# A change to a kernel

A Trainium2 kernel in Tile. Each change is traced through the code before it is run; then its result is given, and at the end why.

## The inputs

From the reference program:

~~~python
D_MODEL = 1024
BATCH = 1
SEQ = 512
DEPTH = 2
CHUNK = 64
N_A = max(1, DEPTH // 2)
N_B = DEPTH - N_A
GDN_HEADS = 8
GDN_HEAD_DIM = 128
GDN_WIDTH = GDN_HEADS * GDN_HEAD_DIM
CONV_WIDTH = 4
SB_HEADS = 16
SB_HEAD_DIM = 64
SB_WIDTH = SB_HEADS * SB_HEAD_DIM
Q_BLOCK = 128
EPS = 1e-6
DEPTH_2 = 1
ATT_HEADS = 16
ATT_KV_HEADS = 2
ATT_HEAD_DIM = 64
WINDOW = 128
ROPE_DIM = ATT_HEAD_DIM // 4
ROPE_THETA = 500000.0
ML_HEADS = 8
ML_QK_DIM = 64
ML_V_DIM = 128
ML_CHUNK = 64
GATE_CAP = 15.0
PEER_HEADS = 8
PEER_KEY_DIM = 128
N_KEYS = 128
N_EXPERTS = N_KEYS * N_KEYS
PEER_TOPK = 16
PEER_TOKEN_BLOCK = 128
ATT_Q_W = ATT_HEADS * ATT_HEAD_DIM
ATT_KV_W = ATT_KV_HEADS * ATT_HEAD_DIM
ML_QK_W = ML_HEADS * ML_QK_DIM
ML_V_W = ML_HEADS * ML_V_DIM
IN_SPLITS = (ATT_Q_W, ATT_KV_W, ATT_KV_W, ML_QK_W, ML_QK_W, ML_V_W, ML_HEADS, ML_HEADS, ML_V_W, D_MODEL, D_MODEL)
IN_WIDTH = ATT_Q_W + 2 * ATT_KV_W + 2 * ML_QK_W + 2 * ML_V_W + 2 * ML_HEADS + 2 * D_MODEL
def setup_inputs(seed=0):
    out = dict(first_inputs(seed))
    for name, value in second_inputs(seed + 1).items():
        if name != "x":
            out[name + "_2"] = value
    return out
def setup_inputs(seed=0):
    import zlib
    import numpy as np
    out = dict(_drawn_inputs(seed))
    spreads = {}
    factors = {'norm_g': 3.134,
     'o_gain_a': 4.105,
     'kv_norm_g': 5.047,
     'b_ada_kv': 3.674,
     'k_gain': 8.0,
     'q_gain_b': 8.0,
     'ml_i_bias_2': 64.0,
     'q_norm_gain_2': 37.782,
     'k_norm_gain_2': 33.661,
     'attn_sinks_2': 64.0,
     'ml_out_norm_gain_2': 30.4,
     'norm1_gain_2': 2.878,
     'norm2_gain_2': 8.0}
    for name, (base, spread) in spreads.items():
        noise = np.random.default_rng([zlib.crc32(name.encode()), seed]).standard_normal(out[name].shape)
        drawn = base * np.exp(spread * noise) if base else spread * noise
        out[name] = __import__('jax').numpy.asarray(drawn.astype(out[name].dtype))
    for name, factor in factors.items():
        out[name] = (out[name] * factor).astype(out[name].dtype)
    return out
~~~

## The kernel

This version passes the check below. Parts that the changes do not touch are left out, as marked.

~~~python
import math
from contextlib import ExitStack
import numpy as np
import concourse.bass as bass
import concourse.tile as tile
from concourse import mybir
from concourse._compat import with_exitstack
F32 = mybir.dt.float32
F32R = mybir.dt.float32r
I32 = mybir.dt.int32
U32 = mybir.dt.uint32
BF16 = mybir.dt.bfloat16
# ... lines 13 to 15 left out
P = 128
T = 512
D = 1024
KC = D // P
NT = T // P
EPS = 1e-6
NEG = -float(2.0 ** 100)
CONST = {n: i for i, n in enumerate((
    "id", "one", "bd", "nui", "sbm", "dcm", "str", "lv0", "lv1", "lv2", "lv3", "lv4", "lv5", "lv0t",
    "wp", "wc", "sel"))}
class Net:
    def __init__(self, ctx, tc, a, dump=None):
# ... lines 28 to 31 left out
        self.ps = ctx.enter_context(tc.tile_pool(name="ps", bufs=2, space=bass.MemoryType.PSUM))
# ... lines 33 to 40 left out
    def ring(self, blocks, raw, split, part=KC):
# ... lines 42 to 45 left out
        self.ws = self.wstack.enter_context(self.tc.tile_pool(name=f"ws{self.uid}", bufs=split, side="right"))
    def pj(self):
        if self.spare:
            tag = self.spare.pop(0)
            if tag != "pj":
                return self.pg(tag)
        self.uid += 1
        return self.ps.tile([P, 512], F32, tag="pj", name=f"pj{self.uid}")
    def psum(self, stack, **bufs):
        self.uid += 1
        self.pp = stack.enter_context(self.tc.tile_pool(name=f"pp{self.uid}", bufs=1, space=bass.MemoryType.PSUM))
        self.pbufs = bufs
        self.tag = next(iter(bufs))
    def pg(self, tag=None):
        self.uid += 1
        tag = tag or self.tag
        return self.pp.tile([P, 512], F32, tag=tag, name=f"{tag}{self.uid}", bufs=self.pbufs[tag])
# ... lines 63 to 74 left out
    def split(self, h, l, src, ea=None, eb=None):
        nc = self.nc
        if ea is None:
            nc.scalar.activation(h, src, AF.Copy)
        else:
            ea.tensor_copy(h, src)
        return (eb or nc.vector).tensor_tensor(l, src, h.bitcast(F32), op=ALU.subtract)
    def mm3(self, out, lh, ll, rh, rl, start, stop):
        mm = self.nc.tensor.matmul
        mm(out, lh, rh, start=start, stop=False)
        mm(out, lh, rl, start=False, stop=False)
        mm(out, ll, rh, start=False, stop=stop)
    def colsum(self, out, sq, n, first=True, last=True):
        for i in range(NT):
            self.nc.tensor.matmul(out[:, i:i + 1], sq[:, i * P:(i + 1) * P], self.ones[:, :1], start=first and i == 0,
                                  stop=last, skip_group_check=True)
    def rsqrt(self, pool, src, shape, scale, name, bufs=None):
        nc = self.nc
        n = math.prod(shape)
        v = pool.tile([P, n], F32, tag=f"rv{n}", name=f"rv_{name}", **({} if bufs is None else {"bufs": bufs}))
# ... lines 95 to 97 left out
    def rows_of(self, cols, psum=None):
        p = self.pg(psum)
# ... lines 100 to 102 left out
    def setup(self):
        nc, a, const = self.nc, self.a, self.const
        self.cols = const.tile([P, a["cols"].shape[1]], F32, name="cols")
# ... lines 106 to 127 left out
    def ada(self, pool, w, j, bias, out, off=False):
# ... lines 129 to 134 left out
        def two():
# ... lines 136 to 138 left out
        return two
    def rstd(self, pool, xT, name, psum=None):
# ... lines 141 to 148 left out
        return self.rows_of(v, psum)
# ... lines 150 to 162 left out
    def modnorm_block(self, pool, xT, r, scale, shift, H, L, name, k, tag="n", bufs=None):
        nc = self.nc
        n = pool.tile([P, T], F32, tag=tag, name=f"n_{name}{k}", **({} if bufs is None else {"bufs": bufs}))
# ... lines 166 to 170 left out
        self.split(H[:, k], L[:, k], n, eb=nc.gpsimd if k % 2 else nc.vector)
    def wtile(self, w, j0, n=2, ks=slice(0, KC)):
# ... lines 173 to 175 left out
        for j in range(n):
            raw = self.wr.tile([P, KC, P], F32, tag="raw", name=f"wr{self.uid}_{j}")
# ... lines 178 to 180 left out
        def at(k):
            f = k // self.part
            if f not in parts:
                fs = slice(max(f * self.part, ks.start), min((f + 1) * self.part, ks.stop))
                wh = self.ws.tile([P, self.blocks, self.part, P], F32R, tag="wh", name=f"wh{self.uid}")
                wl = self.ws.tile([P, self.blocks, self.part, P], F32R, tag="wl", name=f"wl{self.uid}")
                o = slice(fs.start - f * self.part, fs.stop - f * self.part)
                for j, raw in enumerate(raws):
                    self.split(wh[:, j, o], wl[:, j, o], raw[:, fs], eb=nc.gpsimd if self.uid % 9 else nc.vector)
# ... lines 190 to 193 left out
    def proj_T(self, w, j0, nblk, act, cb, ks=slice(0, KC)):
# ... lines 195 to 207 left out
    def proj_tok(self, w, j0, nblk, act, cb):
        H, L = act
        for g in range(0, nblk, 2):
            n = min(2, nblk - g)
            at = self.wtile(w, j0 + g, n)
            for i2 in range(0, NT, 2):
                p = self.pj()[:, :2 * n * P].rearrange("p (i c) -> p i c", i=2)
                for i in range(2):
                    tt = slice((i2 + i) * P, (i2 + i + 1) * P)
                    for k in range(KC):
                        self.mm3(p[:, i].rearrange("p (j c) -> p j c", j=n), H[:, k, tt], L[:, k, tt], *at(k), k == 0, k == KC - 1)
                cb(g, n, i2, p)
    def proj_small(self, w16, act, cb):
        H, L = act
        p = self.pg()
        for i in range(NT):
            for k in range(KC):
                self.mm3(p[:, i * 16:(i + 1) * 16], H[:, k, i * P:(i + 1) * P], L[:, k, i * P:(i + 1) * P],
                         w16[0][:, k], w16[1][:, k], k == 0, k == KC - 1)
        cb(p[:, :NT * 16].rearrange("p (i c) -> p i c", i=NT))
    def residual(self, w, act, gate, x_in, x_out, scratch=None, parts=(slice(0, KC),)):
        nc = self.nc
        held = {}
        def cb(j, p, first, last):
            src = x_in(j) if first else held.pop(j)
            out = x_out[:, j] if last else src
            if gate is None:
                nc.vector.tensor_tensor(out, src, p, op=ALU.add)
            else:
                nc.vector.scalar_tensor_tensor(out, p, gate[:, j:j + 1], src, op0=ALU.mult, op1=ALU.add)
            held[j] = out
            if last:
                held["sq"] = self.square(out, src if scratch is None else scratch(j), held.get("sq"), nc.vector)
        for ks in parts:
            self.proj_T(w, 0, KC, act, lambda j, p: cb(j, p, ks is parts[0], ks is parts[-1]), ks=ks)
        self.uid += 1
        self.rms = self.mean([held["sq"]], f"x{self.uid}")
COLS = {}
def _layout_cols(widths):
    o = 0
    for name, w in widths:
        COLS[name] = (o, w)
        o += w
    return o
_layout_cols([("norm_g", 16), ("b_ada", 48), ("kv_norm_g", 8), ("b_ada_kv", 16),
              ("conv_w", 96), ("o_gain", 1), ("k_gain", 1), ("q_gain", 1),
              ("norm1", 8), ("qn", 64), ("kn", 64), ("ml_gain", 8), ("norm2", 8),
              ("alog", 1), ("dtb", 1), ("mib", 1), ("mfb", 1), ("sink", 16), ("invf", 8)])
class Gdn(Net):
# ... lines 257 to 267 stand in the diff
        self.mods = self.const.tile([P, 64], F32, name="mods")
        m = lambda o, n=8: self.mods[:, o:o + n]
        self.mod0, self.mod1, self.modk = m(0, 24), m(24, 24), m(48, 16)
        with ExitStack() as st:
            self.ring(1, self.RAW, self.SB_, self.PART)
            self.psum(st, n=2, v0=1, v1=1, s0=1, s1=1)
            hp = st.enter_context(tc.tile_pool(name="g_h", bufs=1))
            rw = st.enter_context(tc.tile_pool(name="g_rows", bufs=1))
            ap = st.enter_context(tc.tile_pool(name="g_ada", bufs=2))
            ac = st.enter_context(tc.tile_pool(name="g_adac", bufs=1))
            hH = hp.tile([P, KC, T], F32R, tag="hH", name="hH")
            hL = hp.tile([P, KC, T], F32R, tag="hL", name="hL")
            act = (hH, hL)
            w = a["w_in_a"]
            rts = ExitStack()
            rt = rts.enter_context(tc.tile_pool(name="g_rt", bufs=1))
            with tc.tile_pool(name="g_t", bufs=2) as tmp, tc.tile_pool(name="g_ada0", bufs=self.A0) as ap0:
                xT = self.xtile("x0")
                self.ada_setup(ac, ap)
                for k in range(KC):
                    (nc.sync if k % 2 else nc.scalar).dma_start(xT[:, k], a["xT"][k * P:(k + 1) * P, :])
                first = {cb: (p, tmp.tile([P, KC, P], F32, name=f"w0_{cb}", bufs=1)) for cb, p in zip(
                    self.FIRST, (self.pj(), self.pj(), self.pg("s0"), self.pg("v0"), self.pg("v1")))}
                w16 = [tmp.tile([P, KC, 40], dt, name=f"w16{n}", bufs=1) for n, dt in (("", F32), ("h", F32R), ("l", F32R))]
                r = self.rstd(tmp, xT, "l0", psum="n")
                pba = self.pg("s1")
                sc = rw.tile([P, KC], F32, name="sc0")
                parts = {}
                for k in range(KC):
                    if k % 2 == 0:
                        for cb, (p, raw) in first.items():
                            nc.sync.dma_start(raw[:, k:k + 2], w[cb][:, k:k + 2])
                        if k == 0:
                            nc.sync.dma_start(w16[0], a["w16_a"])
                            self.split(w16[1], w16[2], w16[0])
                    for j in (8 + k, k):
                        self.ada(ap0, a["w_ada"][0], j, self.col("b_ada", j, 1), self.mod0[:, j:j + 1], j in self.OFF)()
                    nc.vector.scalar_tensor_tensor(sc[:, k:k + 1], self.mod0[:, 8 + k:9 + k], 1.0, self.col("norm_g", k, 1),
                                                   op0=ALU.add, op1=ALU.mult)
                    self.modnorm_block(tmp, xT, r, sc, self.mod0[:, :8], hH, hL, "l0", k)
                    for cb, (p, raw) in first.items():
                        if k % 2 == 0:
                            parts[cb] = [tmp.tile([P, 2, P], F32R, tag=f"w0{s}", name=f"w0{s}{cb}_{k}", bufs=self.WB) for s in "hl"]
                            self.split(*parts[cb], raw[:, k:k + 2], eb=nc.gpsimd)
# ... lines 312 to 314 left out
                first = {cb: p for cb, (p, _) in first.items()}
            self.spare = self.SPARE_0.split()
# ... lines 317 to 323 left out
            nc.scalar.activation(nea, self.col("alog")[:8], AF.Exp)
            nc.scalar.activation(t1, pa, AF.Abs, bias=dtb)
            nc.scalar.activation(t1, t1, AF.Exp, scale=-1.0)
# ... lines 327 to 333 left out
            nc.scalar.activation(t2, G, AF.Exp)
# ... lines 335 to 337 left out
            nc.scalar.activation(kd, kd, AF.Exp)
# ... lines 339 to 341 left out
            pc = self.pg("n")
# ... lines 343 to 349 left out
            self.split(rr[0:8], rr[32:40], G)
            self.split(rr[64:72], rr[96:104], beta)
            rts.close()
            self.hs = st.enter_context(tc.tile_pool(name="g_hs", bufs=1))
            hd = st.enter_context(tc.tile_pool(name="g_hd", bufs=1))
# ... lines 355 to 379 left out
            came = [self.ada(ap, *late.pop(0)) for _ in range(2)]
# ... lines 381 to 392 left out
            def project(h):
                for cb in range(h, 32, 8):
                    done = (lambda j, p: conv(cb, p)) if cb < 24 else lambda j, p: silu_z(h, p)
                    if cb in first:
                        done(0, first[cb])
# ... lines 398 to 412 left out
            for k in range(KC):
                self.split(oH[:, k], oL[:, k], oT[:, k])
# ... lines 415 to 420 left out
            class Out:
                def __getitem__(_, at):
# ... lines 423 to 429 left out
    def rep(self, j, rr):
        p = self.pg()
        self.nc.tensor.matmul(p, self.selr[:, j:j + 1].to_broadcast([P, P]), rr, start=True, stop=True)
        return p
    def gdn_head(self, hd, h, q, k, v, z, gcol, rows, oT):
        nc = self.nc
        dcm, strm, lvs, lv0t = self.masks
        mm = nc.tensor.matmul
        self.tag = "n"
        new = lambda tag, shape, bufs=1: hd.tile([P] + shape, F32, tag=tag, name=f"{tag}{h}", bufs=bufs)
        late = lambda tag, shape, bufs=1: self.hs.tile([P] + shape, F32, tag=tag, name=f"{tag}{h}", bufs=bufs)
# ... lines 441 to 443 left out
        ss = new("kss", [NT], 2)
        sq = new("sq", [T], 2)
        pk = self.pg()
        for i in range(NT):
            nc.tensor.transpose(pk[:, i * P:(i + 1) * P], k[:, i * P:(i + 1) * P], self.ident)
        for i in range(NT):
            tt = slice(i * P, (i + 1) * P)
# ... lines 451 to 455 left out
        kw, kd, vb = new("kw", [NT, P], 2), late("kd", [NT, P], 2), new("vb", [NT, P], 2)
# ... lines 457 to 459 left out
        kb = new("kb", [T])
        nc.vector.tensor_tensor(kb, k, self.rows_of(bk), op=ALU.mult)
        sq = new("sq", [T], 2)
        nc.scalar.activation(sq, q, AF.Square)
        p = self.pg()
# ... lines 465 to 468 left out
        eg = new("eg", [T])
        nc.scalar.activation(eg, pG, AF.Exp)
        A, B = late("A", [NT, P], 3), new("B", [NT, P], 2)
# ... lines 472 to 474 left out
        nc.scalar.activation(A, A, AF.Exp)
        nc.gpsimd.tensor_tensor(B, A, strm.unsqueeze(1).to_broadcast([P, NT, P]), op=ALU.mult)
        for i2 in range(0, NT, 2):
            p = self.pg().rearrange("p (i a c) -> p i a c", i=2, a=2)
            for i in range(2):
                tt = slice((i2 + i) * P, (i2 + i + 1) * P)
                for j, x in enumerate((kb, q)):
                    mm(p[:, i, j], k[:, tt], x[:, tt], start=True, stop=True)
# ... lines 483 to 490 left out
        p = self.pg()
# ... lines 492 to 495 left out
        p = self.pg()
        for i in range(NT):
            nc.tensor.transpose(p[:, i * P:(i + 1) * P], B[:, i], self.ident)
        Ls = new("Ls", [NT, P], 2)
# ... lines 500 to 502 left out
        X, XT = new(f"X{v}", [NT, P], 2), new(f"XT{v}", [NT, P])
# ... lines 504 to 507 left out
        for lv in range(1, 6):
            Lm = new(f"Lm{v}", [NT, P])
            nc.gpsimd.tensor_tensor(Lm, Ls, bc(lvs[lv]), op=ALU.mult)
            if lv > 1:
                pW = self.pg()
                for i in range(NT):
                    nc.tensor.transpose(pW[:, i * P:(i + 1) * P], X[:, i], self.ident)
                XT = new(f"XT{v}", [NT, P])
                nc.scalar.copy(XT, v4(pW))
            pY = self.pg()
            for i in range(NT):
                mm(pY[:, i * P:(i + 1) * P], Lm[:, i], X[:, i], start=True, stop=True)
            Y = new(f"Y{v}", [NT, P])
            nc.scalar.copy(Y, v4(pY))
            pZ = self.pg()
            for i in range(NT):
                mm(pZ[:, i * P:(i + 1) * P], XT[:, i], Y[:, i], start=True, stop=True)
            X2 = new(f"X{v}", [NT, P], 2)
# ... lines 526 to 528 left out
        p = self.pg()
        for i in range(NT):
            mm(p[:, i * P:(i + 1) * P], X[:, i], vb[:, i], start=True, stop=True)
        nc.scalar.copy(u, v4(p))
        p = self.pg()
        for i in range(NT):
            mm(p[:, i * P:(i + 1) * P], kw[:, i], X[:, i], start=True, stop=True)
# ... lines 536 to 539 left out
        ps = self.pg(f"s{h % 2}")
        S = None
        for c in range(T // 64):
            i, b = divmod(c, 2)
            pr, qr = slice(b * 64, b * 64 + 64), slice(64 - b * 64, 128 - b * 64)
            R, pS = ps[:, b * 256:b * 256 + P], ps[:, b * 256 + P:b * 256 + 256]
            if S is not None:
                mm(R, WQ[:, i, b].rearrange("p a c -> p (a c)"), S, start=True, stop=True, skip_group_check=True)
                nc.vector.tensor_tensor(u[pr, i], u[pr, i], R[pr], op=ALU.subtract)
                nc.scalar.copy(o[pr, i], R[qr])
            if c < T // 64 - 1:
                mm(pS, kd[pr, i], u[pr, i], start=True, stop=True, skip_group_check=True)
                S2 = late(f"S{h % 2}", [P], 2)
                if S is None:
                    nc.vector.tensor_copy(S2, pS)
                else:
                    nc.vector.scalar_tensor_tensor(S2, S, gl[:, c:c + 1], pS, op0=ALU.mult, op1=ALU.add)
                S = S2
        for i in range(NT):
            mm(ps[:, i * P:(i + 1) * P], A[:, i], u[:, i], start=True, stop=True, skip_group_check=True)
# ... lines 560 to 563 left out
        for _ in range(2):
            nc.vector.tensor_tensor(ss, ss, rq, op=ALU.mult)
        r = self.rsqrt(self.hs, ss, [NT], 1.0 / 128, f"o{h}", bufs=2)
        nc.vector.tensor_tensor(r, r, rq, op=ALU.mult)
        nc.gpsimd.tensor_tensor(o, o, r.unsqueeze(2).to_broadcast([P, NT, P]), op=ALU.mult)
        for i in range(NT):
            nc.tensor.transpose(ps[:, i * P:(i + 1) * P], o[:, i], self.ident)
        self.aside(nc.vector.scalar_tensor_tensor(oT[:, h], ps, self.ogh, z, op0=ALU.mult, op1=ALU.mult))
DH_SCALE = float(128 ** -0.5)
class Sb(Gdn):
    def headnorm(self, pool, name, gain, out, after=None, swap=None):
        nc = self.nc
        xs = {}
        def cb(g, n, i2, p):
            w = 2 * n
            x = pool.tile([P, T], F32, tag="nsq", name=f"nsq_{name}{g}_{i2}", bufs=3)[:, :w * 128]
            x = x.rearrange("p (i a b) -> p i a b", i=2, b=64)
            pv = p.rearrange("p i (a b) -> p i a b", b=64)
            nc.scalar.activation(x, pv, AF.Square)
            ss = pool.tile([P, 2, w], F32, tag=f"nss{w}", name=f"nss_{name}{g}_{i2}")
            nc.vector.tensor_reduce(ss, x, axis=AX.X, op=ALU.add)
            r = self.rsqrt(pool, ss.rearrange("p i a -> p (i a)"), [2 * w], 1.0 / 64, f"{name}{g}_{i2}")
            r = r.rearrange("p (i a) -> p i a", i=2).unsqueeze(3).to_broadcast([P, 2, w, 64])
            nc.vector.tensor_tensor(x, pv, r, op=ALU.mult)
            if after is not None:
                after(x, i2)
            xs[i2] = x
            if i2 < NT - 2:
                return
            for j in range(n):
                for which in (0, 1)[:1 if swap is None else 2]:
                    pT = self.pg(self.TT)
                    for t2 in range(0, NT, 2):
                        src = xs[t2][:, :, 2 * j:2 * j + 2]
                        if which:
                            sw = pool.tile([P, 2, 2, 64], F32, tag="nsw", name=f"nsw_{name}{g}_{t2}")
                            for e in range(2):
                                nc.gpsimd.tensor_copy(sw[:, :, e], src[:, :, 1 - e])
                            src = sw
                        for i in range(2):
                            t0 = (t2 + i) * P
                            nc.tensor.transpose(pT[:, t0:t0 + P], src[:, i].rearrange("p a b -> p (a b)"), self.ident)
                    nc.scalar.activation(swap if which else out(g + j), pT, AF.Copy, scale=gain)
        return cb
    def sb(self, x1):
        nc, tc, a = self.nc, self.tc, self.a
        with ExitStack() as st:
            self.ring(2, self.R1, *self.S1)
            self.psum(st, **({"l": 5, "x": 1} if self.LT else {"l": 4, "x": 1, "t": 1}))
            self.TT = "l" if self.LT else "t"
            hp = st.enter_context(tc.tile_pool(name="s_h", bufs=1))
            kv = st.enter_context(tc.tile_pool(name="s_kv", bufs=1))
            wk = st.enter_context(tc.tile_pool(name="s_wk", bufs=2))
            big = lambda tag, name: hp.tile([P, KC, T], F32R, tag=tag, name=name)
            kH, kL, hH, hL = big("kH", "kH"), big("kL", "kL"), big("hH1", "hH1"), big("hL1", "hL1")
            idr, sbm, nui = self.load_const(kv, ("id", "sbm", "nui"), F32R)
            nones = kv.tile([P, P], F32R, name="nones")
            nc.vector.tensor_scalar(nones, self.ones, -1.0, None, op0=ALU.mult)
            r = self.rstd(wk, x1, "l1")
            tc.keep_in_program_order(nc.scalar.preload_act_table_set("natural_log_exp_and_others"))
            sk, sc = kv.tile([P, KC], F32, name="sck"), kv.tile([P, KC], F32, name="sc1")
            nc.vector.scalar_tensor_tensor(sk, self.modk[:, 8:16], 1.0, self.col("kv_norm_g"), op0=ALU.add, op1=ALU.mult)
            nc.vector.scalar_tensor_tensor(sc, self.mod1[:, 8:16], 1.0, self.col("norm_g", 8, 8), op0=ALU.add, op1=ALU.mult)
            qg = kv.tile([P, 1], F32, name="qg8")
            nc.vector.tensor_scalar(qg, self.col("q_gain"), 0.125, None, op0=ALU.mult)
            self.spare = self.SPARE_SB.split()
            self.modnorm(wk, x1, r, sk, self.modk[:, :8], kH, kL, "lk", "q1", 4)
            self.modnorm(wk, x1, r, sc, self.mod1[:, :8], hH, hL, "l1", "q1", 4)
            kT = kv.tile([P, KC, T], F32, name="kT")
            v = kv.tile([P, NT, D], F32, name="v")
            self.proj_tok(a["w_kv"], 0, 8, (kH, kL), self.headnorm(wk, "k", self.col("k_gain"), lambda j: kT[:, j]))
            self.proj_tok(a["w_kv"], 8, 8, (kH, kL),
                          lambda g, n, i, p: nc.scalar.copy(v[:, i:i + 2, g * P:(g + n) * P], p))
            oH, oL = big("kH", "oH1"), big("kL", "oL1")
            z = {}
            def silu_z(j, p):
                t = z[j] = wk.tile([P, T], F32, tag="z1", name=f"z1_{j}", bufs=3)
                nc.vector.tensor_scalar(t, p, -80.0, None, op0=ALU.max)
                nc.scalar.activation(t, t, AF.Exp, scale=-1.0)
                nc.scalar.activation(t, t, AF.Ln, bias=1.0)
                nc.scalar.activation(t, t, AF.Exp, scale=-1.0)
                nc.vector.tensor_tensor(t, t, p, op=ALU.mult)
            q = {}
            def query(j):
                q[j] = wk.tile([P, T], F32, tag="q1", name=f"q1_{j}", bufs=4)
                return q[j]
            for j2 in range(0, 8, 2):
                self.proj_tok(a["w_in_b"], j2, 2, (hH, hL), self.headnorm(wk, f"q{j2}", qg, lambda j: query(j2 + j)))
# ... lines 652 to 703 stand in the diff
    GA, GM = (0, 0, 0, 8), (0, 0, 0, 8)
    def rope_tables(self, pool):
        nc = self.nc
        n = NT * 8
        pi = pool.tile([P, NT], I32, name="pos_i")
        nc.sync.dma_start(pi, self.a["pos"])
        pf = pool.tile([P, NT], F32, name="pos_f")
        nc.vector.tensor_copy(pf, pi)
        ang = pool.tile([P, NT, 8], F32, name="ang")
        nc.vector.tensor_tensor(ang, pf.unsqueeze(2).to_broadcast([P, NT, 8]),
                                self.col("invf").unsqueeze(1).to_broadcast([P, NT, 8]), op=ALU.mult)
        out = []
        for quarter in (0.25, 0.0):
            k = pool.tile([P, NT, 8], F32, name=f"turns{int(quarter * 4)}")
            r = pool.tile([P, NT, 8], F32, name=f"rope{int(quarter * 4)}")
            nc.vector.tensor_scalar(k, ang, 1.0 / (2 * math.pi), quarter, op0=ALU.mult, op1=ALU.add)
            nc.vector.tensor_scalar(k, k, ROUND, None, op0=ALU.add)
            nc.vector.tensor_scalar(k, k, ROUND, None, op0=ALU.subtract)
            if quarter:
                nc.vector.tensor_scalar(k, k, quarter, None, op0=ALU.subtract)
            src = ang
            for c in (TWO_PI_1, TWO_PI_2, TWO_PI_3):
                nc.vector.scalar_tensor_tensor(r, k, -c, src, op0=ALU.mult, op1=ALU.add)
                src = r
            nc.vector.tensor_scalar(r, r, 3.1415925, -3.1415925, op0=ALU.min, op1=ALU.max)
            nc.scalar.activation(r, r, AF.Sin)
            out.append(r)
        return out
    def rope(self, pool, cos, sin, gain, w):
        nc = self.nc
        def after(x, i2):
            g = gain.unsqueeze(1).unsqueeze(1).to_broadcast([P, 2, w, 64])
            nc.gpsimd.tensor_tensor(x, x, g, op=ALU.mult)
            c = cos[:, i2:i2 + 2].unsqueeze(2).to_broadcast([P, 2, w, 8])
            s = sin[:, i2:i2 + 2].unsqueeze(2).to_broadcast([P, 2, w, 8])
            t = pool.tile([P, 4, 2, w, 8], F32, tag=f"rope{w}", name="rope_t")
            x1, x2 = x[:, :, :, 0:8], x[:, :, :, 8:16]
            for k, (u, v) in enumerate(((x1, c), (x2, s), (x2, c), (x1, s))):
                nc.vector.tensor_tensor(t[:, k], u, v, op=ALU.mult)
            nc.vector.tensor_tensor(x1, t[:, 0], t[:, 1], op=ALU.subtract)
            nc.vector.tensor_tensor(x2, t[:, 2], t[:, 3], op=ALU.add)
        return after
    def window_pair(self, wk, j, qT, kTx, v, wmask, idr, aH, aL):
        nc = self.nc
        mm = nc.tensor.matmul
        kv = j // 4
        po = self.pg("x")
        sink = self.col("sink", 2 * j, 2).unsqueeze(1).to_broadcast([P, 2, 2])
        for t2 in range(0, NT, 2):
            small = lambda n: wk.tile([P, 2, 2], F32, tag=n, name=f"{n}{j}_{t2}", bufs=3)
            mx, den, sm = small("mx"), small("den"), small("sm")
            lg = []
            for e in range(2):
                L = self.pg("l").rearrange("p (i s) -> p i s", i=2)
                lg.append(L)
                pr = slice(e * 64, e * 64 + 64)
                for i in range(2):
                    tb = t2 + i
                    n = P if tb == 0 else 2 * P
                    mm(L[:, i], idr, wmask[tb > 0], start=True, stop=False)
                    mm(L[:, i, 2 * P - n:], qT[pr, tb * P:(tb + 1) * P], kTx[e == kv][pr, (tb + 1) * P - n:(tb + 1) * P],
# ... lines 765 to 769 left out
            nc.scalar.activation(den, den, AF.Exp)
            Pm = [wk.tile([P, 2, 2 * P], F32, tag="Pm", name=f"Pm{j}_{t2}_{e}", bufs=4) for e in range(2)]
            for e in range(2):
                for i in range(2):
                    nc.scalar.activation(Pm[e][:, i], lg[e][:, i], AF.Exp, bias=mx[:, i, e:e + 1], accum_out=sm[:, i, e:e + 1])
            nc.vector.tensor_tensor(den, den, sm, op=ALU.add)
            nc.vector.reciprocal(den, den)
            for e in range(2):
                pr = slice(e * 64, e * 64 + 64)
                pT = self.pg("pt")
# ... lines 780 to 787 left out
                PT = wk.tile([P, 4, P], F32, tag="PT", name=f"PT{j}_{e}_{t2}")
# ... lines 789 to 791 left out
                for i in range(2):
                    tb = t2 + i
                    n = min(tb + 1, 2)
                    for b in range(n):
                        mm(po[pr, tb * P:(tb + 1) * P], v[:, tb + 1 - n + b, kv * 64:kv * 64 + 64], PT[:, k],
                           start=b == 0, stop=b == n - 1)
                        k += 1
        self.split(aH[:, j], aL[:, j], po)
    def gate_rows(self, rows, rw, tmp, act):
# ... lines 801 to 803 left out
        self.split(w16[1], w16[2], w16[0])
        p = self.pg()
# ... lines 806 to 810 left out
        row = lambda n, w=T: rest.pop() if w == T else rt.tile([8, w], F32, name=f"m_{n}")
# ... lines 812 to 818 left out
        nc.scalar.activation(t, f, AF.Abs)
        nc.scalar.activation(t, t, AF.Exp, scale=-1.0)
# ... lines 821 to 843 left out
        nc.scalar.activation(wi, wi, AF.Exp)
        nc.vector.tensor_tensor(ch(ws), ch(av), bc(ml), op=ALU.subtract)
        nc.scalar.activation(ws, ws, AF.Exp)
        nc.vector.tensor_tensor(b, b, M, op=ALU.add)
        nc.scalar.activation(b, b, AF.Exp, scale=-2.0)
        nc.vector.tensor_scalar(M, M, -1.0, None, op0=ALU.mult)
        pc = self.pg()
# ... lines 851 to 858 left out
        self.split(rr[0:8], rr[32:40], M)
        self.split(rr[64:72], rr[96:104], wi)
# ... lines 861 to 864 left out
    def mlstm_pair(self, wk, j, qT, kT, mv, gcol, rr, selp, dcm, mo, hH, hL):
        nc = self.nc
        mm = nc.tensor.matmul
        v4 = lambda t: t.rearrange("p (i c) -> p i c", i=NT)
        new = lambda tag, shape, bufs=2: wk.tile([P] + shape, F32, tag=tag, name=f"{tag}_{j}", bufs=bufs)
        p = self.pg()
        mm(p, selp[:, j].rearrange("p e c -> p (e c)"), rr, start=True, stop=True)
        qd = new("mqd", [2, T])
        for e in range(2):
            pr = slice(e * 64, e * 64 + 64)
            nc.gpsimd.memset(qd[64 - e * 64:128 - e * 64, e], 0.0)
            nc.vector.tensor_tensor(qd[pr, e], qT[pr], p[pr], op=ALU.mult)
        dc = new("mdc", [8])
        nc.vector.tensor_copy(dc, p.rearrange("p (n c) -> p n c", c=64)[:, :, 63])
        p = self.pg()
        for i in range(NT):
            nc.tensor.transpose(p[:, i * P:(i + 1) * P], kT[:, i * P:(i + 1) * P], self.ident)
        kw = new("mkw", [NT, 2, 64])
# ... lines 883 to 885 left out
        for e in range(2):
            h = 2 * j + e
            pr = slice(e * 64, e * 64 + 64)
            pm = self.rep(h, rr)
            W = new("mW", [NT, P])
# ... lines 891 to 893 left out
            nc.scalar.activation(W, W, AF.Exp)
            p = self.pg()
            for i in range(NT):
                mm(p[:, i * P:(i + 1) * P], kT[pr, i * P:(i + 1) * P], qT[pr, i * P:(i + 1) * P], start=True, stop=True)
            PT[e] = new("mPT", [NT, P], 3)
            nc.vector.tensor_tensor(PT[e], v4(p), W, op=ALU.mult)
        num = [self.pg("num")[:, :3 * (P + 1)].rearrange("p (g c) -> p g c", c=P + 1) for _ in range(3)]
        at = lambda i, e: num[(2 * i + e) // 3][:, (2 * i + e) % 3]
        C = None
        for c in range(T // 64):
            i, b = divmod(c, 2)
            sr = slice(b * 64, b * 64 + 64)
            ct = slice(c * 64, c * 64 + 64)
            for e in range(2):
                if b == 0:
                    mm(at(i, e), PT[e][:, i], mv[:, i, e], start=(2 * i + e) % 3 == 0, stop=True, skip_group_check=True)
                if C is not None:
                    mm(at(i, e)[sr], qd[:, e, ct], C, start=False, stop=True, skip_group_check=True)
            if c < T // 64 - 1:
                pC = self.pg("pc")[:, :P + 1]
                for e in range(2):
                    mm(pC[e * 64:e * 64 + 64], kw[sr, i, e], mv[sr, i, e], start=True, stop=True)
                C2 = new("mC", [P + 1], 3)
# ... lines 917 to 921 left out
        d2, ss = new("md2", [NT, 2]), new("mss", [NT, 2])
        o = new("mo_t", [2 * NT, P], 1)
# ... lines 924 to 938 left out
        for e in range(2):
            p = self.pg()
            for i in range(NT):
                nc.tensor.transpose(p[:, i * P:(i + 1) * P], o[:, 2 * i + e], self.ident)
            x = new("msq", [T])
            nc.vector.scalar_tensor_tensor(x, p, self.mlgh[:, 2 * j + e:2 * j + e + 1], mo(2 * j + e), op0=ALU.mult, op1=ALU.mult)
            self.split(hH[:, 2 * j + e], hL[:, 2 * j + e], x)
    def second(self, x):
        nc, tc, a = self.nc, self.tc, self.a
        w = a["w_in"]
        with ExitStack() as st:
            hp = st.enter_context(tc.tile_pool(name="c_h", bufs=1))
            ct = st.enter_context(tc.tile_pool(name="c_c", bufs=1))
# ... lines 952 to 957 left out
            rw = st.enter_context(tc.tile_pool(name="m_rw", bufs=1))
            self.ring(2, 2, *self.S2)
            qk = st.enter_context(tc.tile_pool(name="m_qk", bufs=2))
# ... lines 961 to 967 left out
            with ExitStack() as s1:
                self.TT = "t"
                self.psum(s1, l=3, x=1, t=1, pt=1)
                wk = s1.enter_context(tc.tile_pool(name="c_wk", bufs=2))
                c1 = s1.enter_context(tc.tile_pool(name="c_c1", bufs=1))
                idr, wp, wc = self.load_const(c1, ("id", "wp", "wc"), F32R)
                wmask = c1.tile([P, 2, 2 * P], F32R, name="wmask")
# ... lines 975 to 979 left out
                cos, sin = self.rope_tables(c1)
                r = self.rstd(wk, x, "l2")
                self.spare = self.SPARE_2.split()
                self.modnorm(wk, x, r, self.col("norm1"), None, hH, hL, "l2", "qT", 4)
                kT, kTs = c1.tile([P, T], F32, name="kT2"), c1.tile([P, T], F32, name="kTs2")
                v = c1.tile([P, NT, P], F32, name="v2")
                knorm = self.headnorm(wk, "ak", 1.0, lambda j: kT, self.rope(wk, cos, sin, self.col("kn"), 2), kTs)
# ... lines 987 to 991 left out
                def query(j):
                    q[j] = wk.tile([P, T], F32, tag="qT", name=f"qT{j}", bufs=4)
                    return q[j]
                def gates(c0, out, todo, n):
# ... lines 996 to 999 left out
                    if n:
                        j0 = todo[0]
                        self.proj_T(w, c0 + j0, n, act, lambda j, p: gate(j0 + j, p))
                        del todo[:n]
                todo = list(range(KC))
                for j2 in range(0, 8, 2):
                    self.proj_tok(w, j2, 2, act, self.headnorm(wk, f"aq{j2}", 0.125, lambda j: query(j2 + j),
                                                               self.rope(wk, cos, sin, self.col("qn"), 4)))
                    for j in (j2, j2 + 1):
                        self.window_pair(wk, j, q[j], {True: kT, False: kTs}, v, wmask, idr, aH, aL)
                    if j2 == 2:
                        gcol, rr, selp = self.gate_rows(mix, rw, c1, act)
# ... lines 1012 to 1014 left out
            with ExitStack() as s2:
                self.psum(s2, w=2, num=3, pc=1)
                self.mlgh = rw.tile([P, 8], F32, name="mlgh")
                nc.vector.tensor_scalar(self.mlgh, self.col("ml_gain"), 0.5, None, op0=ALU.mult)
                wk = s2.enter_context(tc.tile_pool(name="m_wk", bufs=2))
# ... lines 1020 to 1050 left out
            for k in range(KC):
                self.split(xH[:, k], xL[:, k], mix[:, k])
# ... lines 1053 to 1055 left out
class Peer(Second):
    NH, K = 8, 16
# ... lines 1058 to 1065 left out
    def peer(self, x, out, dense, sparse):
        nc, tc, a = self.nc, self.tc, self.a
        NH, K = self.NH, self.K
        ND = len(dense)
        N = ND * P
        with ExitStack() as st:
            self.ring(2, 3, *self.S3)
            c = st.enter_context(tc.tile_pool(name="p_c", bufs=1))
            dram = st.enter_context(tc.tile_pool(name="p_dram", bufs=1, space=bass.MemoryType.DRAM))
            s1 = ExitStack()
            self.psum(s1, s=2, m=3, c=1)
# ... lines 1077 to 1089 left out
            self.gp = st.enter_context(tc.tile_pool(name="p_g", bufs=self.LAG + 2))
            qT = s1.enter_context(tc.tile_pool(name="p_q", bufs=1)).tile([P, NH, T], F32, name="pqT")
            with tc.tile_pool(name="p_t", bufs=2) as tmp:
                r = self.rstd(tmp, x, "l3")
                self.spare = self.SPARE_P.split()
                for k in range(KC):
                    n = tmp.tile([P, T], F32, tag="n", name=f"n_l3{k}")
                    nc.vector.scalar_tensor_tensor(n, x[:, k], self.col("norm2", k, 1), r, op0=ALU.mult, op1=ALU.mult)
                    self.split(nH[:, k], nL[:, k], n, eb=nc.gpsimd if k % 2 else nc.vector)
                    for i in sparse:
                        p = self.pg("m")
# ... lines 1101 to 1104 left out
                self.proj_T(a["peer_w_query"], 0, 8, (nH, nL), lambda j, p: nc.scalar.copy(qT[:, j], p))
            self.wstack.close()
            self.raw = st.enter_context(tc.tile_pool(name="p_raw", bufs=3, side="right"))
            self.tab = st.enter_context(tc.tile_pool(name="p_tab", bufs=2, side="right"))
            self.ww = st.enter_context(tc.tile_pool(name="p_w", bufs=3, side="right"))
            self.act = nH[:, :, dense[0] * P:dense[0] * P + N], nL[:, :, dense[0] * P:dense[0] * P + N]
            wk = s1.enter_context(tc.tile_pool(name="p_wk", bufs=1))
# ... lines 1112 to 1131 left out
            for i in sparse:
                gate, d1, d2 = self.peer_pick(wk, i, qT, keys, small)
# ... lines 1134 to 1141 left out
            for i in dense:
                self.rate = self.SLOW
                gate, d1, d2 = self.peer_pick(wk, i, qT, keys, small)
# ... lines 1145 to 1148 left out
            self.psum(st, acc=6)
            self.combine(st, x, dense, G, out, wait)
# ... lines 1151 to 1158 left out
    def peer_pick(self, wk, i, qT, keys, small):
        nc = self.nc
        NH, K = self.NH, self.K
        new = lambda tag, shape, dt=F32, bufs=1: wk.tile([P] + shape, dt, tag=tag, name=f"{tag}_{i}", bufs=bufs)
        ts, ti = new("ts", [NH, 2, K], bufs=2), new("ti", [NH, 2, K], U32)
        for h4 in range(0, NH, 4):
            for p in range(2):
                pr = slice(p * 64, p * 64 + 64)
                ps = self.pg("s")
                for h in range(4):
                    nc.tensor.matmul(ps[:, h * P:(h + 1) * P], qT[pr, h4 + h, i * P:(i + 1) * P], keys[pr, h4 + h], start=True, stop=True)
                sc = wk.tile([P, 4, P], F32, tag="sc", name=f"sc{i}_{h4}_{p}", bufs=2)
                nc.scalar.copy(sc, ps.rearrange("p (h c) -> p h c", h=4))
                self.fill(self.PICK / 16)
                for h in range(4):
                    self.top16(wk, ts[:, h4 + h, p], ti[:, h4 + h, p], sc[:, h], P, f"a{i}_{h4 + h}_{p}")
        NC = 4 * K + 12 * 4
        cand = new("cand", [NH, NC])
# ... lines 1177 to 1180 left out
        best, pos = new("best", [NH, K]), new("pos", [NH, K], U32)
        for h in range(NH):
            self.fill(self.PICK / 16)
            self.top16(wk, best[:, h], pos[:, h], cand[:, h], NC, f"b{i}_{h}")
        gate = new("gate", [NH, K], bufs=2)
        nc.vector.tensor_tensor(gate, best, best[:, :, 0:1].to_broadcast([P, NH, K]), op=ALU.subtract)
        nc.scalar.activation(gate, gate, AF.Exp)
        sm = new("gsum", [NH])
# ... lines 1189 to 1191 left out
        tif = new("tif", [NH, 2, K], BF16)
        nc.vector.tensor_copy(tif, ti)
        pf = pos.rearrange("p h k -> p (h k)")
        digit = new("digit", [2, NH * K], U32)
        wide = new("wide", [3, NH * K])
# ... lines 1197 to 1200 left out
        place = new("place", [2, NH, K], BF16)
# ... lines 1202 to 1207 left out
        for half in range(2):
            hot = new("hot", [NH, K, K], BF16)
            nc.vector.tensor_tensor(hot.rearrange("p h k c -> p (h k) c"),
                                    place[:, half].rearrange("p h k -> p (h k)").unsqueeze(2).to_broadcast([P, NH * K, K]),
                                    small.unsqueeze(1).to_broadcast([P, NH * K, K]), op=ALU.is_equal)
            nc.vector.tensor_tensor(hot, hot, tif[:, :, half].unsqueeze(2).to_broadcast([P, NH, K, K]), op=ALU.mult)
            o = new(f"part{half}", [NH, K], bufs=2)
# ... lines 1215 to 1221 left out
    def gate_matrix(self, wk, dram, i, gate, d1, d2, iota, iota8):
# ... lines 1223 to 1225 left out
        p = self.pg("c")
# ... lines 1227 to 1232 left out
        for tg in range(P // TG):
            stage = wk.tile([P, P, TG], F32, tag="stage", name=f"stage{i}_{tg}", bufs=2)
            for t8 in range(0, TG, 8):
                self.fill(self.BUILD / 16)
                tt = slice(tg * TG + t8, tg * TG + t8 + 8)
                one = wk.tile([P, 8, P], F32, tag="one", name=f"one{i}_{tg}_{t8}", bufs=2)
                nc.vector.tensor_tensor(one, iota.unsqueeze(1).to_broadcast([P, 8, P]),
                                        sl[:, 0, tt].unsqueeze(2).to_broadcast([P, 8, P]), op=ALU.is_equal)
                hot = wk.tile([P, P, 8], BF16, tag="hot2", name=f"hot{i}_{tg}_{t8}", bufs=2)
                nc.vector.tensor_tensor(hot, iota8, slb[:, tt].unsqueeze(1).to_broadcast([P, P, 8]), op=ALU.is_equal)
                two = wk.tile([P, 8, P], F32, tag="two", name=f"two{i}_{tg}_{t8}", bufs=2)
                nc.gpsimd.tensor_tensor(two, hot.rearrange("p j t -> p t j"),
                                        sl[:, 2, tt].unsqueeze(2).to_broadcast([P, 8, P]), op=ALU.mult)
                for t4 in range(0, 8, 4):
                    pm = self.pg("m")
                    for t in range(4):
                        nc.tensor.matmul(pm[:, t * P:(t + 1) * P], one[:, t4 + t], two[:, t4 + t], start=True, stop=True)
# ... lines 1250 to 1257 left out
    def gather(self, n, pool=None, vector=None):
        nc, tc = self.nc, self.tc
        behind = lambda ins: ExitStack() if ins is None else tc.issue_after(ins.ins)
        for _ in range(n):
            if self.gs:
                i, name, s = self.gs.pop(0)
                idx = self.gstate[i][1]
                g = self.gp.tile([P, D], F32, tag="g", name=f"g{name}{i}_{s}")
# ... lines 1266 to 1284 left out
    def table(self, pool, name, j, eb):
# ... lines 1286 to 1289 left out
        return h, l, self.split(h, l, raw, eb=eb)
    def activations(self, j, N, eb=None):
        wh, wl, pool = self.table(self.tab, "down", j, eb or self.nc.gpsimd)
        pa = self.pj()[:, :N]
        for k in range(KC):
            ks = slice(k * P, (k + 1) * P)
# ... lines 1296 to 1299 left out
    def combine(self, st, x, dense, G, out, wait):
        nc, tc, a = self.nc, self.tc, self.a
        mm = nc.tensor.matmul
        JG, TG, ND = self.JG, self.TG, len(dense)
        N = ND * P
        up = st.enter_context(tc.tile_pool(name="p_up", bufs=3))
        wk = st.enter_context(tc.tile_pool(name="p_k", bufs=2))
        po = [[self.pg("acc") for _ in range(2)] for _ in dense]
        for z, i in enumerate(dense):
            for k in range(KC):
                mm(po[z][k // 4][:, k % 4 * P:(k % 4 + 1) * P], x[:, k, i * P:(i + 1) * P], self.ident,
                   start=k % 4 == 0, stop=False, skip_group_check=True)
# ... lines 1312 to 1318 left out
        for n, (_, j) in enumerate(order):
# ... lines 1320 to 1336 left out
            self.split(h, l, w)
            for z in range(ND):
                zs = slice(z * P, (z + 1) * P)
                for b in range(2):
                    bs = slice(b * T, (b + 1) * T)
                    for lh, rh in ((h, uh), (h, ul), (l, uh)):
                        mm(po[z][b], lh[:, zs], rh[:, bs], start=False, stop=n == P - 1 and rh is uh and lh is l, skip_group_check=True)
# ... lines 1344 to 1348 left out
        for z, i in enumerate(dense):
            o = self.raw.tile([P, D], F32, tag="raw", name=f"o{i}")
            for b in range(2):
                (nc.scalar.copy if b else nc.vector.tensor_copy)(o[:, b * T:(b + 1) * T], po[z][b])
# ... lines 1353 to 1361 left out
def consts():
    n = np.arange(128)
    p, f = n[:, None], n[None, :]
    same = (p // 64) == (f // 64)
# ... lines 1366 to 1371 left out
    B.append(np.where(p < f, 0.0, NEG))
    B.append(np.where((p <= f) & same, 0.0, NEG))
# ... lines 1374 to 1378 left out
    B.append(np.where(f > p, 0.0, NEG))
    B.append(np.where(f <= p, 0.0, NEG))
# ... lines 1381 to 1388 left out
def columns(i):
# ... lines 1390 to 1397 left out
    two = lambda v: np.concatenate([np.ravel(v)] * 2)
    row = lambda v: np.broadcast_to(np.asarray(v, f32).reshape(1, -1), (128, np.size(v)))
    parts = [col(i["norm_g"]), col(i["b_ada"]), col(i["kv_norm_g"]), col(i["b_ada_kv"]),
             col(i["conv_w_a"][0]), col(i["o_gain_a"]), col(two(i["k_gain"])), col(two(i["q_gain_b"])),
# ... lines 1402 to 1406 left out
def blocks(w):
    r, c = w.shape
# ... lines 1409 to 1411 left out
def rows40(w):
    o = np.zeros((128, 8, 40), np.float32)
    o[:, :, :8], o[:, :, 32:] = np.split(rows16(w), 2, axis=2)
    return o
def turned(w):
    return np.ascontiguousarray(w.T.reshape(-1, 128, w.shape[0]))
# ... lines 1418 to 1437 left out
def kernel(**inputs):
# ... lines 1439 to 1442 left out
    for name, x in arrays(inputs).items():
        feed[f"in_{name}"] = x
        args[name] = nc.dram_tensor(f"in_{name}", x.shape, mybir.dt.from_np(x.dtype), kind="ExternalInput").ap()
# ... lines 1446 to 1450 left out
~~~

## The check

Each version is built for the chip and then run in the instruction-level simulator with its race detector on. The run must end, and the outputs must be finite and agree with the reference within bounds. A version can fail by a data race, a semaphore race, a deadlock, NaN or inf, wrong values, a read of memory that it has not written, or a refusal by the build. The simulator fills memory that was never written with NaN and refuses most reads of bytes that still belong to an earlier tile. Tile gives a tile its slot at its first write; tiles of one tag take their slots in the order in which the code first writes them, while other ready work may be reordered; a deadlock over slots is found when the kernel is built. The race detector takes semaphore waits and drains, with what follows from them, as order. Queue order serves between TensorE's matmuls and transposes, except in the row-tile case below; on another engine it does not order a compute instruction's write after an earlier compute instruction's read, whatever the distance. It also counts as data races, when nothing orders them, two engines on one PSUM bank and 32-partition quadrant, reads included; two matmuls from different row tiles of one tiling mode into one bank and quadrant; and two Pool instructions in which different Q7 cores both read or both write the same 16 partitions, the cores being counted from each operand's start partition. A wait on an engine's compute instruction covers its earlier compute instructions. Most reads of SBUF or PSUM bytes last written under another tensor's name are refused, padding included.

## Change 1, to the kernel above

~~~diff
--- before.py
+++ after.py
@@ -257,11 +257,12 @@
     SPARE_SB, SPARE_2, SPARE_P = "pj pj l l", "pj pj l l", "pj pj s s"
     RAW, SB_, PART = 3, 3, 2
     FIRST, OFF, A0, WB, SPARE_0, SQ = (0, 8, 16), (), 12, 6, "v0", 8
-    LT = 0
+    LT = 1
+    SP = 6
     YB = 8
     EARLY_A, EARLY_OUT = (slice(0, 7), slice(7, 8)), (slice(0, 6), slice(6, 8))
     RATE, LV = 1.0, 100
-    S1, S2, S3, R1 = (4, 4), (6, 2), (3, 4), 4
+    S1, S2, S3, R1 = (3, 4), (6, 2), (3, 4), 3
     def gdn(self):
         nc, tc, a = self.nc, self.tc, self.a
         H_, DH = 8, 128
@@ -652,52 +653,51 @@
                 self.proj_T(a["w_in_b"], 8 + j2, 2, (hH, hL), lambda j, p: silu_z(j2 + j, p))
                 for j in (j2, j2 + 1):
                     po = self.pg("x")
-                    for e in range(2):
-                        self.sb_head(wk, 2 * j + e, kT[:, j], q[j], v, po, idr, sbm, nui, nones)
+                    self.sb_pair(wk, j, kT[:, j], q[j], v, po, idr, sbm, nui, nones)
                     nc.vector.tensor_tensor(z[j], po, z[j], op=ALU.mult)
                     self.split(oH[:, j], oL[:, j], z[j])
             self.residual(a["w_out_b"], (oH, oL), self.mod1[:, 16:24], lambda j: x1[:, j], x1,
                           lambda j: wk.tile([P, T], F32, tag="nsq", name=f"sqx2_{j}", bufs=3), self.EARLY_OUT)
             self.dump("x2", x1)
         return x1
-    def sb_head(self, wk, h, kT, qT, v, po, idr, sbm, nui, nones):
+    def sb_pair(self, wk, j, kT, qT, v, po, idr, sbm, nui, nones):
         nc = self.nc
         mm = nc.tensor.matmul
-        pr = slice(h % 2 * 64, h % 2 * 64 + 64)
-        banks = {0: self.pg(), 1: self.pg(), 2: self.pg()}
-        where = {0: (0, 0), 1: (1, 0), 2: (2, 0), 3: (1, 384)}
-        width = {0: 512, 1: 512, 2: 256}
-        reg = lambda t, b: t[where[b][0]][:, where[b][1]:where[b][1] + (NT - b) * P]
-        sp, spH, spL, wt = {}, {}, {}, {}
-        for k in (1, 2, 0):
-            first = True
-            for b in ((1, 3) if k == 1 else (k,)):
-                R = reg(banks, b)
-                mm(R, kT[pr, b * P:(b + 1) * P], qT[pr, b * P:], start=first, stop=False, skip_group_check=True)
-                mm(R[:, :P], idr, sbm, start=False, stop=True, skip_group_check=True)
-                first = False
-            n = width[k]
-            L_ = banks[k][:, :n]
-            new = lambda tag, dt=F32, bufs=1: wk.tile([P, n], dt, tag=f"{tag}{k}", name=f"{tag}{k}_{h}", bufs=bufs)
-            s = sp[k] = new("sp", F32, 2)
-            nc.scalar.activation(s, L_, AF.Abs)
+        half = [slice(e * 64, e * 64 + 64) for e in range(2)]
+        names = ("b0", "b1", "c", "a0", "a1")
+        bank = {n: self.pg() for n in names}
+        def reg(t, e, b):
+            n, o = {0: (f"a{e}", 0), 1: (f"b{e}", 0), 2: ("c", e * 256), 3: (f"b{e}", 384)}[b]
+            return t[n][:, o:o + (NT - b) * P]
+        for two in (((0, 1), (1, 1)), ((0, 3), (1, 2)), ((1, 3), (0, 2)), ((0, 0), (1, 0))):
+            for e, b in two:
+                mm(reg(bank, e, b), kT[half[e], b * P:(b + 1) * P], qT[half[e], b * P:],
+                   start=(e, b) not in ((0, 3), (1, 3), (0, 2)), stop=False, skip_group_check=True)
+            for e, b in two:
+                mm(reg(bank, e, b)[:, :P], idr, sbm, start=False, stop=True, skip_group_check=True)
+        sH, sL, wt = {}, {}, {}
+        new = lambda tag, n, dt=F32, bufs=1: wk.tile([P, T], dt, tag=tag, name=f"{tag}_{n}_{j}", bufs=bufs)
+        for n in names:
+            s = new("sp", n, F32, self.SP)
+            nc.scalar.activation(s, bank[n], AF.Abs)
             nc.scalar.activation(s, s, AF.Exp, scale=-1.0)
             nc.scalar.activation(s, s, AF.Ln, bias=1.0)
-            nc.vector.scalar_tensor_tensor(s, L_, 0.0, s, op0=ALU.max, op1=ALU.add)
-            spH[k], spL[k] = new("sH", F32R), new("sL", F32R)
-            self.split(spH[k], spL[k], s, ea=nc.vector if k else None, eb=nc.gpsimd if k == 2 else nc.vector)
-        for k in (1, 2, 0):
-            for b in ((1, 3) if k == 1 else (k,)):
+            nc.vector.scalar_tensor_tensor(s, bank[n], 0.0, s, op0=ALU.max, op1=ALU.add)
+            sH[n], sL[n] = new(f"sH{n}", n, F32R), new(f"sL{n}", n, F32R)
+            self.split(sH[n], sL[n], s, ea=nc.vector if n < "b" else None, eb=nc.gpsimd if n == "c" else nc.vector)
+        for n, own in (("b0", ((0, 1), (0, 3))), ("b1", ((1, 1), (1, 3))), ("c", ((0, 2), (1, 2))), ("a0", ((0, 0),)), ("a1", ((1, 0),))):
+            for e, b in own:
                 for b2 in range(b, NT):
                     m = nui if b2 == b else nones
-                    R = reg(banks, b)[:, (b2 - b) * P:]
-                    for s in (spH, spL):
-                        mm(R, m, reg(s, b2), start=False, stop=True, skip_group_check=True)
-            n = width[k]
-            wt[k] = wk.tile([P, n], F32, tag=f"sp{k}", name=f"wt{k}_{h}", bufs=2)
-            nc.scalar.activation(wt[k], banks[k][:, :n], AF.Exp)
+                    R = reg(bank, e, b)[:, (b2 - b) * P:]
+                    for s in (sH, sL):
+                        mm(R, m, reg(s, e, b2), start=False, stop=True, skip_group_check=True)
+            wt[n] = new("sp", f"w{n}", F32, self.SP)
+            nc.scalar.activation(wt[n], bank[n], AF.Exp)
         for b in range(NT):
-            mm(po[pr, b * P:], v[:, b, h * 64:(h + 1) * 64], reg(wt, b), start=b == 0, stop=b == NT - 1)
+            for e in range(2):
+                h = 2 * j + e
+                mm(po[half[e], b * P:], v[:, b, h * 64:(h + 1) * 64], reg(wt, e, b), start=b == 0, stop=b == NT - 1)
 TWO_PI_1, TWO_PI_2, TWO_PI_3 = 6.28125, 0.0019350051879882812, 3.019916050561733e-07
 ROUND = 1.5 * 2.0 ** 23
 class Second(Sb):
~~~

### Trace

1. The hunks in order.
   - Constants: `LT` 0→1, new `SP = 6`, `S1` (4,4)→(3,4), `R1` 4→3. These touch PSUM tags `l`/`t` in `sb`, tag `sp`, and the weight ring of `sb`.
   - Call site: two `sb_head` calls per `j` become one `sb_pair`; `po` (tag `x`) is shared as before.
   - `sb_pair` scores: five banks `b0 b1 c a0 a1` of tag `l`, new start flags, and the two head halves interleaved.
   - `sb_pair` softplus: tags `sp` (6 bufs) and `sH{n}`, `sL{n}` (1 buf each), all [128,512].
   - `sb_pair` accumulation and exp: `wt[n]` reuses tag `sp`.
   - `sb_pair` output: the `e` loop moves inside `b`, writing `po[half[e], b*P:]`.

2. PSUM count. `self.psum(st, **({"l": 5, "x": 1} if self.LT ...` gives 6 banks, and pool `ps` has bufs=2 for `pj`. That is 8 of 8, as before (4+1+1+2). `self.TT` becomes `"l"`, a key of `pbufs`, so `self.pg(self.TT)` resolves. `second` resets `self.TT = "t"` with its own `t=1`.

3. SBUF count, per partition.
   - Old: `sp0`, `sp1` two each of 2048 and `sp2` two of 1024 make 10240. `sH`/`sL` for 0 and 1 are 8192 and for 2 are 2048. Total 20480.
   - New: `sp` 6×2048 = 12288, plus ten `sH*`/`sL*` of 2048 = 20480. Total 32768, growth 12288.
   - Ring: `wh` and `wl` are 2·4·128·4 = 4096 each, and one fewer of each saves 8192. One fewer `raw` of 8·128·4 saves 4096. Saving 12288.
   - The net is zero, provided `raw` sizes the `wr` pool (that line is left out). No growth to refuse.

4. Ring with 3 raw and 3 split, part 4. Does a `proj_tok` group hold more than it may? A group takes 2 raws, and `at(k)` makes f=0 and f=1, so 2 `wh` and 2 `wl` stay live across both `i2` trips. 2 ≤ 3; the next group's first part takes the third slot, and its second waits for a group that needs nothing from it. `residual` with parts 0:6 and 6:8 makes at most two parts per `wtile` call. `peer` already runs `ring(2, 3, 3, 4)` through `proj_T`. No cycle.

5. Regions. `reg`: b=0 gives `a{e}` at 0, width 512; b=1 gives `b{e}` 0..384; b=3 gives `b{e}` 384..512; b=2 gives `c` at 0..256 (e=0) or 256..512 (e=1). Every bank is filled exactly to 512 columns. So the whole-bank reads `nc.scalar.activation(s, bank[n], AF.Abs)` meet no unwritten column.

6. Start flags by hand.
   - Pair 1: (0,1) on `b0` and (1,1) on `b1` start True, clearing each bank. Then `sbm` adds onto their first 128 columns.
   - Pair 2: (0,3) on `b0` 384..512, start False; the bits there are clear, so it overwrites. (1,2) on `c` 256..512, start True.
   - Pair 3: (1,3) on `b1`, False, overwrites. (0,2) on `c` 0..256, False, overwrites clear bits.
   - Pair 4: (0,0) and (1,0) start True on `a0`, `a1`.
   The Trainium skill's PSUM page states this idiom: `first_mm` only on the first matmul of a bank, with disjoint columns for later groups. Could the scheduler issue (0,2) ahead of (1,2)? Both write bank `c` of one tile, and Tile keeps queue order between two TensorE accesses of a bank. The flags hold.

7. Row tiles. `kT[half[e], ...]` has K=64, so e=0 and e=1 are different row tiles, and each output spans all four quadrants. Do two of them meet in a bank? Pair 1: `b0` against `b1`. Pair 2: `b0` against `c`. Pair 3: `b1` against `c`. Pair 4: `a0` against `a1`. Never one bank within a pair.
   Across pairs, `b0` gets only row tile 0 and `b1` only row tile 64. Bank `c` gets row tile 64 from (1,2) and row tile 0 from (0,2), which is the dangerous place. Between them stands `mm(reg(bank, 1, 2)[:, :P], idr, sbm, ...)` on bank `c`, with K=128. It occupies all rows and is not of the 64-row mode, so queue order serves from (1,2) to it and from it to (0,2). The two half-array writes are therefore ordered through it. Loop order supplies it: the second inner `for e, b in two` finishes before the next pair begins.

8. Engines on one bank. ACT reads `bank["b0"]` whole, after all its matmuls by tracked dependency. DVE's `scalar_tensor_tensor(s, bank[n], 0.0, s, ...)` reads `s`, so it follows the ACT chain. The second-phase `mm(R, m, ...)` writes the bank after both reads, and the final Exp reads after those. All are accesses of one tile, so Tile places the waits.

9. Operand reads in phase two. For (0,1): b2=1 reads `sH["b0"]` 384 wide into R of 384; b2=2 reads `sH["c"]` 0..256 into R from column 128; b2=3 reads `sH["b0"]` 384..512 into the last 128. For (1,2): b2=2 reads `c` 256..512, and b2=3 reads `b1` 384..512. For (0,0): `a0`, `b0`, `c`, `b0`. All `sH`, `sL` are written by the earlier loop over all five names, from pre-accumulation banks. The sums equal the removed code's per head.

10. Slots of `sp`. Writes per pair: five `s`, then five `wt`. `wt[b0]` takes the sixth slot, and `wt[b1]` takes one freed when an `s` has been split. `s` is last read by `split`, and no reader of it is dependent on `wt`. Five `wt` are held until the `po` matmuls, 5 ≤ 6, and those depend on no later `s`. The next pair gets one spare slot and then waits on finished work. `sH{n}` with one buffer waits only on the previous pair's matmuls. No cycle.

11. Slots of `l`. The five banks take all five slots. First-write order b0, b1, c, a0, a1 matches allocation. Who else holds `l`? The row broadcast `r` ends with the `modnorm` calls; the two spare `l` of `SPARE_SB` end with the headnorm reads; `pT` ends at its ACT copy. None needs a pair's bank to finish. `po` on `x` (1 buf) is first written after the previous `z[j]` multiply is traced, which depends on nothing later.

12. Output. `po[half[e], b*P:]` has K=128 and M=64. e=0 writes quadrants 0-1 and e=1 quadrants 2-3, so `start=b == 0` clears only its own half's bits. Interleaving `e` is harmless, and the two are column tiles, not row tiles. `v[:, b, h*64:(h+1)*64]` with h=2j+e selects the same head as before.

13. Engine legality. `split` for `c` puts only the subtraction on GpSimd, over SBUF `s` and `sH`; `n < "b"` is true just for `a0`, `a1`, which use VectorE for the copy. PSUM is read only by ACT and DVE, one PSUM tensor each. `F32R` goes with `nui`, `nones`, `idr`; `F32` goes with `v`, `wt`. Legal.

14. Weighing. Space nets to zero, the banks total 8, no slot cycle exists and the arithmetic is unchanged. The riskiest access is the (0,2) score matmul into bank `c` after row tile 64 wrote there. It is closed by the K=128 `idr, sbm` matmul on `c` between them. The forecast is that the version passes.

Verdict before the run: it passes the check (chance of passing: 86 in 100).

### Result

The version failed with a data race.

~~~text
PsumBankConflict: PSUM bank conflict (core 0): PE WRITE(l415_6371) and the earlier PE WRITE(l415_6371) both use PSUM bank 2, partitions 0-31, and nothing orders them: the earlier instruction is PE instruction #2898 and engine PE is only synchronized with PE instructions through #2862. PSUM collision: two Tensor Engine matmuls from different row tiles (stationary operands at SBUF partitions 64 and 0, tiling mode 64x128) write the same PSUM bank quadrant (partitions 0-127 and 0-127) without ordering. The PE array runs different row tiles of one tiling mode concurrently; on trn2 this is NRT error 1004 (PSUM_COLLISION) at 4 or more fp32 columns per matmul and silently wrong sums at 1-2 columns.
Prior Instruction I-6379 :  PE Matmult out=[dt.float32@l415_6371_set+256:[[512, 128], [1, 256]]] in=[dt.float32@q1_0_6281_set+33024:[[512, 64], [1, 256]], dt.float32@kT_5110_set+262400:[[4096, 64], [1, 128]]] start_tensor_calc=True stop_tensor_calc=False tile_size=(64, 128) tile_position=(64, 0) 
Current Instruction I-6383 :  PE Matmult out=[dt.float32@l415_6371_set:[[512, 128], [1, 256]]] in=[dt.float32@q1_0_6281_set+256:[[512, 64], [1, 256]], dt.float32@kT_5110_set+256:[[4096, 64], [1, 128]]] start_tensor_calc=False stop_tensor_calc=False tile_size=(64, 128) tile_position=(0, 0) 
~~~

## Trying a fix

The message names two score matmuls of `sb_pair` in one tile, `l415_6371`, bank 2. The earlier, I-6379, PE #2898, writes columns 256 to 511 from partitions 64: this is (1, 2) on `c`. The current, I-6383, writes columns 0 to 255 from partitions 0: this is (0, 2). Both have mode 64x128, and PE is synchronized only through #2862. The K=128 `idr, sbm` matmul between them is no wait, so it does not carry order from one row tile to the other. The line placing both heads' block 2 in `c` set this off; the other four banks each take one head. Five banks for twenty blocks leave no bank to spare. So one of the two products must leave the 64-row mode: full K, with zeros for the other head.

~~~diff
--- before.py
+++ after.py
@@ -670,12 +670,16 @@
             n, o = {0: (f"a{e}", 0), 1: (f"b{e}", 0), 2: ("c", e * 256), 3: (f"b{e}", 384)}[b]
             return t[n][:, o:o + (NT - b) * P]
+        new = lambda tag, n, dt=F32, bufs=1: wk.tile([P, T], dt, tag=tag, name=f"{tag}_{n}_{j}", bufs=bufs)
+        pad = new("sp", "q", F32, self.SP)[:, :2 * P]
+        nc.vector.memset(pad[64:128], 0.0)
+        nc.vector.tensor_copy(pad[0:64], qT[half[0], 2 * P:])
         for two in (((0, 1), (1, 1)), ((0, 3), (1, 2)), ((1, 3), (0, 2)), ((0, 0), (1, 0))):
             for e, b in two:
-                mm(reg(bank, e, b), kT[half[e], b * P:(b + 1) * P], qT[half[e], b * P:],
+                rows, rhs = (slice(0, P), pad) if (e, b) == (0, 2) else (half[e], qT[half[e], b * P:])
+                mm(reg(bank, e, b), kT[rows, b * P:(b + 1) * P], rhs,
                    start=(e, b) not in ((0, 3), (1, 3), (0, 2)), stop=False, skip_group_check=True)
             for e, b in two:
                 mm(reg(bank, e, b)[:, :P], idr, sbm, start=False, stop=True, skip_group_check=True)
         sH, sL, wt = {}, {}, {}
-        new = lambda tag, n, dt=F32, bufs=1: wk.tile([P, T], dt, tag=tag, name=f"{tag}_{n}_{j}", bufs=bufs)
         for n in names:
             s = new("sp", n, F32, self.SP)
~~~

Bank `c` now gets one 64-row product and otherwise K=128 matmuls, a mixture that `sb_head` already had in a bank. The zero rows add nothing, and the start flags stand. `pad` takes an `sp` slot, so space does not grow: one `pad` and five `s` fill six, and `wt` follows as `pad` or an `s` is freed. The next `pad` finds the slot beside five `wt`. The risks are a slot cycle or a later race that the first one hid; neither shows in the printed code. Chance of passing: 87 in 100.

The patched version passed the check.

The run confirms that the check's race is gone and that `pad` fits the `sp` slots; the patched version was not run on a chip. The patch removes the pair that the check refuses: bank `c` keeps one 64-row score matmul, and its other score matmul is at full height. It gives up head 0's half-array product there and adds a memset and a copy per pair. "must leave the 64-row mode" is too strong: a wait through another engine would also order the two.

## Why change 1 failed

The check states the rule: queue order serves between TensorE's matmuls and transposes, except between different row tiles of one tiling mode in one bank and quadrant. Disjoint columns do not help, since the conflict is per bank and quadrant, and the Trainium skill's PSUM page leaves that synchronization to software. Before the change, each `sb_head` call handled one head in its own tiles, so no tile took both row tiles, and a reused slot waited for the earlier tile's readers on other engines.

On a chip the skill's measured 1004 and wrong sums concern overlapping row tiles. A K=128 `idr`, `sbm` matmul on `c` sits between these two; whether it separates them on silicon is not settled here, so harm is unclear (not run).

The trace in hindsight. Step 7 found the exact pair and then closed it wrongly. It said of the `idr, sbm` matmul that it "occupies all rows and is not of the 64-row mode, so queue order serves from (1,2) to it and from it to (0,2)". That chained two queue-order relations into an order between different row tiles, which the check excepts. What was needed was printed: `half[1]` and `half[0]` both write into `c`, with no other engine's read between them to supply a wait. The patched version uses only a single link of that kind, between a 64-row product and a full-height one.

Step 6 holds for the start flags, which need only the order of issue. Step 14 then named the access correctly as the riskiest and closed it with the same argument. Steps 2 and 3 recount correctly.

To carry over. When a change interleaves matmuls whose operands start at different row tiles, list every row tile that writes each PSUM bank and quadrant. Where two row tiles of one tiling mode meet there, a cure is needed, such as a real wait or an explicit drain, separate banks or quadrants, or one of the products at full height with zeros; a separate full-height matmul in between was not accepted as order here.
